# A change to a kernel

A Trainium2 kernel in raw Bass. Each change is traced through the code before it is run; then its result is given, and at the end why.

## The inputs

From the reference program:

~~~python
D_MODEL = 1024
BATCH = 1
SEQ = 512
DEPTH = 2
GRID_W = 64
EPS = 1e-6
ROPE_THETA = 10000.0
BLOCK = 128
A_HEADS = 4
A_DK = 128
A_DV = 128
A_CONV = 5
A_CHUNK = 64
A_CONV_CH = 2 * A_HEADS * A_DK + A_HEADS * A_DV
HD = 64
B_HEADS = 4
B_KV = 2
WINDOW = 128
C_HEADS = 4
C_KV = 2
PROJ_SIZES = (A_CONV_CH, A_HEADS * A_DV, 2 * A_HEADS, 2 * A_HEADS,
              B_HEADS * HD, B_KV * HD, B_KV * HD,
              C_HEADS * HD, C_KV * HD, C_KV * HD)
PROJ_DIM = 3088
MIX_WIDTH = A_HEADS * A_DV + B_HEADS * HD + C_HEADS * HD
N_EXPERTS = 16
CAP_FACTOR = 2
D_EXPERT = 1024
kernel_name = "hybrid_parallel_heads_ec_moe_encoder"
_drawn_inputs = setup_inputs
def setup_inputs(seed: int = 0) -> dict:
    key = jax.random.key(seed)
    ks = jax.random.split(key, 20)
    f32 = jnp.float32
    def nrm(k, shape, scale):
        return jax.random.normal(k, shape, f32) * scale
    x = nrm(ks[0], (BATCH, SEQ, D_MODEL), 1.0)
    norm1_g = 1.0 + nrm(ks[1], (DEPTH, D_MODEL), 0.02)
    w_in = nrm(ks[2], (DEPTH, D_MODEL, PROJ_DIM), D_MODEL ** -0.5)
    conv_w = nrm(ks[3], (DEPTH, A_CONV, A_CONV_CH), A_CONV ** -0.5)
    a_log = jnp.log(jax.random.uniform(ks[4], (DEPTH, 2, A_HEADS), f32, 1.0, 16.0))
    dt = jnp.exp(jax.random.uniform(ks[5], (DEPTH, 2, A_HEADS), f32, math.log(1e-3), math.log(1e-1)))
    dt_bias = dt + jnp.log(-jnp.expm1(-dt))
    a_norm_g = 1.0 + nrm(ks[6], (DEPTH, A_DV), 0.02)
    b_qnorm_g = 1.0 + nrm(ks[7], (DEPTH, HD), 0.02)
    b_knorm_g = 1.0 + nrm(ks[8], (DEPTH, HD), 0.02)
    b_sink = nrm(ks[9], (DEPTH, B_HEADS), 0.5)
    c_qnorm_g = 1.0 + nrm(ks[10], (DEPTH, HD), 0.02)
    c_knorm_g = 1.0 + nrm(ks[11], (DEPTH, HD), 0.02)
    w_out = nrm(ks[12], (DEPTH, MIX_WIDTH, D_MODEL), MIX_WIDTH ** -0.5)
    norm2_g = 1.0 + nrm(ks[13], (DEPTH, D_MODEL), 0.02)
    w_router = nrm(ks[14], (DEPTH, D_MODEL, N_EXPERTS), D_MODEL ** -0.5)
    w_gate = nrm(ks[15], (DEPTH, N_EXPERTS, D_MODEL, D_EXPERT), D_MODEL ** -0.5)
    w_up = nrm(ks[16], (DEPTH, N_EXPERTS, D_MODEL, D_EXPERT), D_MODEL ** -0.5)
    w_down = nrm(ks[17], (DEPTH, N_EXPERTS, D_EXPERT, D_MODEL), D_EXPERT ** -0.5)
    return {"x": x, "norm1_g": norm1_g, "w_in": w_in, "conv_w": conv_w,
            "a_log": a_log, "dt_bias": dt_bias, "a_norm_g": a_norm_g,
            "b_qnorm_g": b_qnorm_g, "b_knorm_g": b_knorm_g, "b_sink": b_sink,
            "c_qnorm_g": c_qnorm_g, "c_knorm_g": c_knorm_g, "w_out": w_out,
            "norm2_g": norm2_g, "w_router": w_router, "w_gate": w_gate,
            "w_up": w_up, "w_down": w_down}
def setup_inputs(seed=0):
    import zlib
    import numpy as np
    out = dict(_drawn_inputs(seed))
    spreads = {}
    factors = {'a_norm_g': 3.273,
     'b_qnorm_g': 8.0,
     'b_knorm_g': 8.0,
     'b_sink': 8.0,
     'c_qnorm_g': 8.0,
     'c_knorm_g': 8.0}
    for name, (base, spread) in spreads.items():
        noise = np.random.default_rng([zlib.crc32(name.encode()), seed]).standard_normal(out[name].shape)
        drawn = base * np.exp(spread * noise) if base else spread * noise
        out[name] = __import__('jax').numpy.asarray(drawn.astype(out[name].dtype))
    for name, factor in factors.items():
        out[name] = (out[name] * factor).astype(out[name].dtype)
    return out
~~~

## The kernel

This version passes the check below. Parts that the changes do not touch are left out, as marked.

~~~python
from contextlib import ExitStack
import numpy as np
import concourse.bass as bass
from concourse import mybir
ALU = mybir.AluOpType
ACT = mybir.ActivationFunctionType
F32 = mybir.dt.float32
F32R = mybir.dt.float32r
U32 = mybir.dt.uint32
AX = mybir.AxisListType.X
P = 128
EPS = 1e-6
LAYERS = 2
SEQ = 512
D = 1024
TT = SEQ // P
KD = D // P
HA = 4
# ... lines 19 to 24 left out
NE = 16
CAP = 2 * SEQ // NE
# ... lines 27 to 40 left out
SPLIT_M = 4
PAIRS = NE // 2
# ... lines 43 to 48 left out
CONST_COLS = dict(ident=P, cum=2 * P, level=7 * P, window=3 * P, cos=2 * TT * HD, sin=2 * TT * HD,
                  iota=SEQ, tokid=TT)
def constants():
# ... lines 52 to 61 left out
    def table(pos, dim):
        inv = f(10000.0) ** (-np.arange(0, dim, 2, dtype=f) / f(dim))
        ang = pos.astype(f)[:, None] * inv[None, :]
        sign = np.concatenate([-np.ones(dim // 2), np.ones(dim // 2)])
# ... lines 66 to 72 left out
    c["iota"] = np.broadcast_to(np.arange(SEQ), (P, SEQ))
# ... lines 74 to 84 left out
def bc(ap, axis, shape):
    return ap.unsqueeze(axis).to_broadcast(shape)
def bass_hybrid_encoder(nc, x, rows, cols, norm2, w_in, w_out, w_router, w_gate, w_up, w_down, consts, out):
    ctx = ExitStack()
    with ctx:
        def sem(name):
            return ctx.enter_context(nc.semaphore(name))
        def sb(name, shape, dt=F32, at=None):
            return (at or ctx).enter_context(nc.sbuf_tensor(name, shape, dt))
        X = sb("X", [P, TT, D])
        ident = sb("ident", [P, P])
        ones = sb("ones", [P, P])
# ... lines 97 to 109 left out
        QT, KT = (sb(n, [P, HA, SEQ], at=one) for n in ("QT", "KT"))
# ... lines 111 to 123 left out
        O = sb("O", [P, TT, HA, P], at=mixer)
# ... lines 125 to 133 left out
        S = sb("S", [P, 2, HA, P], at=mixer)
# ... lines 135 to 144 left out
        whi += [sb(f"whi{i}", [P, PIECE], F32R) for i in range(SPLIT, SPLIT_M)]
        wlo += [sb(f"wlo{i}", [P, PIECE], F32R) for i in range(SPLIT, SPLIT_M)]
        EH, EL = (sb(n, [P, TT, D], F32R) for n in ("EH", "EL"))
        idx_rows = sb("idx_rows", [P, (NE + 2) * CAP])
        sel = sb("sel", [P, TT, 2 * CAP], F32R)
        one = ExitStack()
        norm2_row = sb("norm2_row", [P, D], at=one)
        router = sb("router", [P, KD, NE], at=one)
        one.close()
        XE = sb("XE", [P, KD, 2, P], F32R)
        selT = sb("selT", [P, SEQ])
# ... lines 156 to 159 left out
        aff = sb("aff", [P, TT, NE], at=one)
        work = sb("work", [NE, SEQ], at=one)
        best = sb("best", [NE, CAP], at=one)
        best_at = sb("best_at", [NE, CAP], U32, at=one)
        twice = sb("twice", [NE, 2, 2, CAP], at=one)
        spread = sb("spread", [NE, NE, CAP], at=one)
        one.close()
        GU = sb("GU", [P, 2, DE])
        YT = sb("YT", [CAP, D])
        YE = sb("YE", [P, D])
# ... lines 170 to 172 left out
        SG = sb("SG", [P, DE // P, CAP])
        HM = sb("HM", [P, DE // P, CAP])
        HP = sb("HP", [P, DE // P, P], F32R)
        iota = sb("iota", [P, SEQ])
        tokid = sb("tokid", [P, TT])
        fold = sb("fold", [P, CAP])
        slot_tok = sb("slot_tok", [P, PAIRS])
        slot_gate = sb("slot_gate", [P, NE])
        gate_now = sb("gate_now", [P, 2])
        st2 = sb("st2", [P, 32])
        ps = ctx.enter_context(nc.psum_tensor("ps", [P, 8, 512], F32))
# ... lines 184 to 201 left out
        ssO, rsO = small(TT, HA), small(TT, HA)
# ... lines 203 to 211 left out
        s_init, ones_set, s_out = sem("s_init"), sem("ones_set"), sem("s_out")
        raw_full = [sem(f"raw_full{i}") for i in range(RAW_M)]
        par_in, const_in = sem("par_in"), sem("const_in")
        hi_done, lo_done, passes = sem("hi_done"), sem("lo_done"), sem("passes")
        x_sq, x_var, x_std, x_rstd, x_normed = (sem(n) for n in ("x_sq", "x_var", "x_std", "x_rstd", "x_normed"))
        xT_done, hT_hi, hT_lo = sem("xT_done"), sem("hT_hi"), sem("hT_lo")
        pad_set, proj_evac, tap0, conv_done, silu_done = (sem(n) for n in ("pad_set", "proj_evac", "tap0", "conv_done", "silu_done"))
        conv_step = sem("conv_step")
        tok_T, tok_evac, tok_sq, tok_ss = (sem(n) for n in ("tok_T", "tok_evac", "tok_sq", "tok_ss"))
        a_chain, v_chain, p_chain = sem("a_chain"), sem("v_chain"), sem("p_chain")
        qk_var, qk_std, qk_normed, back_T, back_evac = (sem(n) for n in ("qk_var", "qk_std", "qk_normed", "back_T", "back_evac"))
        gate_z, gate_e, gate_w, gate_ln, g_ready = (sem(n) for n in ("gate_z", "gate_e", "gate_w", "gate_ln", "g_ready"))
        cum_done, cum_evac, cum_diff, cum_exp = (sem(n) for n in ("cum_done", "cum_evac", "cum_diff", "cum_exp"))
        gu_ready, row_done, diff_done, dm_exp, eg_exp, masked, nt_base = (sem(n) for n in ("gu_ready", "row_done", "diff_done", "dm_exp", "eg_exp", "masked", "nt_base"))
        qk_done, kk_done, at_done, nt_done, qg_done, kgd_done = (sem(n) for n in ("qk_done", "kk_done", "at_done", "nt_done", "qg_done", "kgd_done"))
        nm_done, t0_done, t0_T, t0_evac = (sem(n) for n in ("nm_done", "t0_done", "t0_T", "t0_evac"))
        x_done, x_evac, y_done, t_new = (sem(n) for n in ("x_done", "x_evac", "y_done", "t_new"))
        w_done, w_evac, v_done, vn_done, o_done, o_evac = (sem(n) for n in ("w_done", "w_evac", "v_done", "vn_done", "o_done", "o_evac"))
        s_done, s_dec, s_new, s_zero = (sem(n) for n in ("s_done", "s_dec", "s_new", "s_zero"))
# ... lines 231 to 237 stand in the diff
        logit_done, logit_max, logit_exp, aff_done, affT_done, chosen, chosen_T, spread_done, rows_done, top_ready = (sem(n) for n in (
            "logit_done", "logit_max", "logit_exp", "aff_done", "affT_done", "chosen", "chosen_T", "spread_done", "rows_done", "top_ready"))
        m_hi, m_lo, m_lo_pool, m_pass = (sem(n) for n in ("m_hi", "m_lo", "m_lo_pool", "m_pass"))
        sel_done, selT_done, gathered, xe_evac = (sem(n) for n in ("sel_done", "selT_done", "gathered", "xe_evac"))
        gu_evac, folded, sg_done, hm_done, hp_hi, hp_lo = (sem(n) for n in ("gu_evac", "folded", "sg_done", "hm_done", "hp_hi", "hp_lo"))
        yt_done, ye_done, zeroed, scattered = (sem(n) for n in ("yt_done", "ye_done", "zeroed", "scattered"))
        slot_free = sem("slot_free")
# ... lines 245 to 317 left out
        def expert_rounds(eng, g, q):
            slot = q % RAW_M
            eng.wait_ge(raw_full[slot], (g * (TURN // RAW_M) + (q // RAW_M + 1 + (LOADS_A if slot < RAW_A else 0))) * 16)
            eng.wait_ge(m_pass, g * TURN + (q + 1))
            nc.scalar.activation(whi[q % SPLIT_M][:, :], raw[slot][:, :], ACT.Copy).then_inc(m_hi, 1)
        def expert_rests(eng, g, q):
            eng.wait_ge(m_hi, g * TURN + (q + 1))
            o, a, b = wlo[q % SPLIT_M][:, :], raw[q % RAW_M][:, :], whi[q % SPLIT_M][:, :]
# ... lines 326 to 329 left out
        with nc.Block() as block:
# ... lines 331 to 338 left out
            def _(pool):
                nc.gpsimd.memset(ones[:, :], 1.0).then_inc(ones_set, 1)
        with nc.Fori(0, LAYERS) as L:
            with nc.Block() as block:
                @block.sync
                def _(sp):
# ... lines 345 to 364 left out
                    sp.wait_ge(x_added, 8)
                    sp.dma_start(norm2_row[:, :], norm2[bass.ds(L, 1), :].to_broadcast([P, D])).then_inc(e_in, 16)
                    sp.dma_start(router[:, :, :], w_router[bass.ds(L, 1), :, :].rearrange("l (k p) e -> p (l k) e", p=P)).then_inc(e_in, 16)
                    for name, dst in (("iota", iota[:, :]), ("tokid", tokid[:, :])):
# ... lines 369 to 372 left out
                    def refill(g, q):
# ... lines 374 to 376 left out
                        sp.sem_inc(slot_free, 1)
# ... lines 378 to 384 left out
                def _(pe):
                    mm = nc.tensor.matmul
# ... lines 387 to 391 left out
                    def to_rows(part):
                        pe.wait_ge(silu_done, (8, 8, NQKV)[part])
                        for i in range(4 * part, 4 * part + 4):
# ... lines 395 to 401 left out
                            for h in range(HA):
                                src = (QT, KT, VD)[c][:, h, t * P:(t + 1) * P]
                                last = nc.tensor.transpose(ps[:, tok_bank(i), h * P:(h + 1) * P], src, ident[:, :])
                            last.then_inc(tok_T, 1)
                    for g in range(GROUPS):
                        for half in range(2):
# ... lines 408 to 416 left out
                            for t in range(4):
# ... lines 418 to 420 left out
                                for kk in range(4):
                                    k = 4 * half + kk
                                    for j, (w, h) in enumerate(((hi, HH), (lo, HH), (hi, HL))):
                                        flags = dict(start=half == 0 and kk == 0 and j == 0, stop=half == 1 and kk == 3 and j == 2)
                                        if g not in REST_OF:
                                            last = mm(ps[:, b, :], w[:, kk, t * P:(t + 1) * P], h[:, k, :], **flags)
                                        else:
                                            last = mm(ps[:, b, 0:RW], h[:, k, t * P:(t + 1) * P], w[:, kk, :], **flags)
# ... lines 429 to 433 left out
                    for d in range(2):
                        g = gdec[:, :, d * HA:(d + 1) * HA]
                        mm(ps[:, 3, d * 16:(d + 1) * 16], cum[:, d, :], g, start=True, stop=True)
                        last = mm(ps[:, 3, 32 + d * 16:48 + d * 16], ones[:, :], g, start=True, stop=True)
                    last.then_inc(cum_done, 1)
                    to_rows(2)
                    for i, (c, h) in enumerate((c, h) for c in (1, 0) for h in range(HA)):
# ... lines 441 to 445 left out
                        for t in range(TT):
                            src = (O, KN)[c][:, t, h, :]
# ... lines 448 to 450 left out
                    def row_sums(t, d):
# ... lines 452 to 457 left out
                        mm(ps[:, 4 * d + 3, :], ones[:, :], spare[d]["GU"][:, :, :].rearrange("p a b -> p (a b)"), start=True, stop=True).then_inc(row_done, 1)
                    def gram(t, d, rows_, read, done):
# ... lines 460 to 462 left out
                        for h in range(HA):
                            last = mm(ps[:, 4 * d + 3, h * P:(h + 1) * P], KT[:, h, tok], rows_[:, h, tok], start=True, stop=True)
# ... lines 465 to 475 left out
                    for d in range(2):
                        gram(0, d, QT, diff_done, qk_done)
# ... lines 478 to 481 left out
                    for t in range(TT):
                        for l in range(1, 7):
                            for d in range(2):
# ... lines 485 to 492 left out
                                for h in range(HA):
                                    last = mm(ps[:, b0, h * P:(h + 1) * P], B["NM"][:, h, :], B["T"][:, h, :], start=True, stop=True)
                                last.then_inc(x_done, 1)
                            if t < TT - 1:
                                for d in range(2):
                                    if l == 2:
                                        row_sums(t + 1, d)
                                    elif l == 3:
                                        gram(t + 1, d, QT, diff_done, qk_done)
                                    elif l == 5 + d:
                                        gram(t + 1, d, KT, at_done, kk_done)
                            for d in range(2):
# ... lines 505 to 508 left out
                                if l == 1 and t > 0:
                                    pe.wait_ge(vn_done, i - 1)
                                    pe.wait_ge(o_evac, i - 1)
                                if l < 6:
                                    for h in range(HA):
                                        mm(ps[:, b0 + 1, h * P:(h + 1) * P], B["TTr"][:, h, :], B["XS"][:, h, :], start=True, stop=True)
                                for h in range(HA):
                                    last = mm(ps[:, b0 + 2, h * P:(h + 1) * P], B["XS"][:, h, :], B["TTr"][:, h, :], start=True, stop=True)
                                last.then_inc(y_done, 1)
                        for d in range(2):
                            i = 2 * t + d
                            B, b0 = delta[d], 4 * d
                            tl = tile_of(d, t)
                            pe.wait_ge(t_new, 2 * ((6 * t + 5) * 2 + d + 1))
                            pe.wait_ge(kgd_done, 2 * (i + 1))
                            for h in range(HA):
                                last = mm(ps[:, b0, h * P:(h + 1) * P], B["KG"][:, h, :], B["TTr"][:, h, :], start=True, stop=True)
                            last.then_inc(w_done, 1)
                        for d in range(2):
                            i = 2 * t + d
                            B, b0 = delta[d], 4 * d
                            tl = tile_of(d, t)
# ... lines 531 to 536 left out
                            for h in range(HA):
                                mm(ps[:, b0 + 1, h * P:(h + 1) * P], B["TTr"][:, h, :], VN_[:, tl, h, :], start=True, stop=False)
                                last = mm(ps[:, b0 + 1, h * P:(h + 1) * P], B["WT"][:, h, :], S[:, d, h, :], start=False, stop=True)
                            last.then_inc(v_done, 1)
                        for d in range(2):
# ... lines 542 to 545 left out
                            for h in range(HA):
                                mm(ps[:, b0 + 2, h * P:(h + 1) * P], buf("QG", d, t)[:, h, :], S[:, d, h, :], start=True, stop=False)
                                last = mm(ps[:, b0 + 2, h * P:(h + 1) * P], buf("AT", d, t)[:, h, :], B["VN"][:, h, :], start=False, stop=True)
                            last.then_inc(o_done, 1)
                            if t < TT - 1:
                                pe.wait_ge(nt_done, i + 3)
                                for h in range(HA):
                                    last = mm(ps[:, b0 + 3, h * P:(h + 1) * P], B["KD"][:, h, :], B["VN"][:, h, :], start=True, stop=True)
# ... lines 554 to 557 left out
                    for t in range(TT):
                        if t == 0:
                            pe.wait_ge(rope_done, TT)
                            pe.wait_ge(o_evac, 8)
# ... lines 562 to 569 left out
                    def scores(u):
# ... lines 571 to 578 left out
                        for j, (a, b) in enumerate(((AQH, AQH), (AQL, AQH), (AQH, AQL))):
                            last = mm(ps[:, u % 3, 0:P * len(kts)], a[base:base + HD, 3 * s + h % 2, qt * P:(qt + 1) * P],
# ... lines 581 to 590 left out
                    def weighted(u):
# ... lines 592 to 596 left out
                        for j, kt in enumerate(kts):
                            v = AT0 + s * 512 + VOFF
                            last = mm(ps[:, 6 + (u // 4) % 2, h * P:(h + 1) * P], probT(u)[:, j * P:(j + 1) * P],
# ... lines 600 to 611 left out
                    for k in range(KD):
                        if k == 0:
                            pe.wait_ge(ob_evac, 2 * TT)
                            pe.wait_ge(oa_done, 1)
                        for t in range(TT):
                            src = O[:, t, k, :] if k < HA else OB[:, t, (k - HA) * P:(k - HA + 1) * P]
# ... lines 618 to 620 left out
                    for m in range(N_OUT):
# ... lines 622 to 624 left out
                        for b in range(8):
                            t, half = divmod(b, 2)
                            for kk in range(2):
                                for j, (w, h) in enumerate(((hi, MH), (lo, MH), (hi, ML))):
                                    last = mm(ps[:, b, :], h[:, 2 * m + kk, t * P:(t + 1) * P], w[:, kk, half * 512:(half + 1) * 512],
                                              start=m == 0 and kk == 0 and j == 0, stop=m == N_OUT - 1 and kk == 1 and j == 2)
                            last.then_inc(passes, 1)
                    def logits(t):
                        pe.wait_ge(hT2_evac, 2 * (t + 1))
# ... lines 634 to 639 stand in the diff
                        if t >= 2:
                            pe.wait_ge(hT2_evac, 2 * (t - 1))
                        for half in range(2):
                            for j in range(4):
                                k = 4 * half + j
                                last = nc.tensor.transpose(ps[:, 2 * (t % 2) + half, j * P:(j + 1) * P], hw[:, t % 2, k * P:(k + 1) * P], ident[:, :])
# ... lines 646 to 650 left out
                    for t in range(TT):
                        last = nc.tensor.transpose(ps[0:NE, 5, t * P:(t + 1) * P], aff[:, t, :], ident[:, :])
                    last.then_inc(affT_done, 1)
                    pe.wait_ge(chosen, 1)
                    for j in range(2):
                        last = nc.tensor.transpose(ps[:, 6, j * NE:(j + 1) * NE], twice[:, j, :, :].rearrange("p a b -> p (a b)"), ident[0:NE, 0:NE])
# ... lines 657 to 671 stand in the diff
                                at = 128 * (2 * (k % 2) + z)
                                copies = 2 if at < 384 else 1
                                o = ps[:, k // 2, at:at + copies * P].rearrange("p (c s) -> p c s", c=copies)
                                for t in range(TT):
                                    last = mm(o, h[:, t, k * P:(k + 1) * P], bc(sel[:, t, :], 1, [P, copies, P]), start=t == 0, stop=t == TT - 1)
                        last.then_inc(gathered, 1)
                    def scatter(ns):
                        for n in ns:
                            t, half = divmod(n, 2)
                            mm(ps[:, 4 + n % 4, :], selT[:, t * P:(t + 1) * P], YE[:, half * 512:(half + 1) * 512], start=True, stop=True).then_inc(scattered, 1)
# ... lines 682 to 687 stand in the diff
                                q = 4 * block + j
                                wait_split(pe, g, q)
                                for kk in range(2):
                                    k = 2 * j + kk
                                    for half in range(2):
                                        for z, w in enumerate((whi, wlo)):
                                            last = mm(ps[:, bank + half, :], lhs(k), two(w[q % SPLIT_M])[:, kk, half * 512:(half + 1) * 512],
                                                      start=k == 0 and z == 0, stop=k == KD - 1 and z == 1)
                                last.then_inc(m_pass, 1)
                        def folds(j):
                            for f in range(DE // P):
                                last = mm(ps[:, 4 + j, f * CAP:(f + 1) * CAP], GU[:, j, f * P:(f + 1) * P], fold[:, :], start=True, stop=True)
# ... lines 700 to 710 left out
                        pe.wait_ge(ye_done, g * 2 + 2)
                        pe.wait_ge(selT_done, g + 1)
# ... lines 713 to 715 left out
                        pe.wait_ge(x_added, g * 8 + 12)
# ... lines 717 to 721 left out
                        pe.wait_ge(x_added, g * 8 + 16)
# ... lines 723 to 735 left out
                        pe.wait_ge(ye_done, g * 2 + 3)
# ... lines 737 to 739 left out
                    pe.wait_ge(ye_done, PAIRS * 2 + 2)
                    pe.wait_ge(selT_done, PAIRS + 1)
                    scatter(range(4))
                    pe.wait_ge(x_added, PAIRS * 8 + 12)
                    scatter(range(4, 8))
                @block.scalar
                def _(act):
# ... lines 747 to 757 left out
                    def silu(ct):
                        dst = (QT, KT, VD)[ct // 4][:, ct % 4, :]
                        act.wait_ge(conv_done, ct + 1)
                        A(dst, dst, ACT.Silu).then_inc(silu_done, 1)
                    def rows_in(i):
                        c, t = TOK[i]
                        act.wait_ge(tok_T, i + 1)
                        A((O, KN, VN_)[c][:, t, :, :], ps[:, tok_bank(i), :].rearrange("p (a b) -> p a b", b=P), ACT.Copy).then_inc(tok_evac, 1)
# ... lines 766 to 770 left out
                    for g in range(GROUPS):
# ... lines 772 to 781 left out
                        if g == FIRST_QKV:
                            act.wait_ge(r_var, 1)
# ... lines 784 to 789 left out
                        for t in range(4):
# ... lines 791 to 801 left out
                            A((QT, KT, VD)[c][:, t, :], XP[:, ct % 2, 0:SEQ], ACT.Copy, scale=cw[:, ct, 0:1]).then_inc(tap0, 1)
# ... lines 803 to 805 left out
                    A(PR[:, :, Z0:Z0 + 512], PR[:, :, Z0:Z0 + 512], ACT.Silu).then_inc(z_silu, 1)
# ... lines 807 to 813 left out
                    for i in range(8):
                        c, h = 1 - i // HA, i % HA
                        act.wait_ge(back_T, i + 1)
                        A((QT, KT)[c][:, h, :], ps[:, i, :], ACT.Copy).then_inc(back_evac, 1)
# ... lines 818 to 869 left out
                    act.wait_ge(oa_var, 1)
                    A(rsO[:, :, :], ssO[:, :, :], ACT.Sqrt).then_inc(oa_std, 1)
# ... lines 872 to 905 left out
                    for t in range(TT):
                        act.wait_ge(x_added, 2 * t + 2)
# ... lines 908 to 916 left out
                              ps[:, 2 * (t % 2) + half, :].rearrange("p (a b) -> p a b", b=P), ACT.Copy).then_inc(hT2_evac, 1)
                    act.wait_ge(logit_max, 1)
                    A(aff[:, :, :], aff[:, :, :], ACT.Exp).then_inc(logit_exp, 1)
                    def tokens_in(i, part):
                        act.wait_ge(gathered, i * 2 + (part + 1))
                        for e in range(2):
# ... lines 923 to 929 stand in the diff
                            A(GU[:, j, :], ps[:, 2 * j:2 * j + 2, :].rearrange("p a b -> p (a b)"), ACT.Copy).then_inc(gu_evac, 1)
                        def gate(n):
                            act.wait_ge(folded, g * 4 + (2 * n + 1))
                            A(SG[:, :, :], ps[:, 4, :].rearrange("p (a b) -> p a b", b=CAP), ACT.Silu).then_inc(sg_done, 1)
                        def hidden_hi(n):
                            act.wait_ge(hm_done, g * 2 + (n + 1))
                            A(HP[:, :, 0:CAP], HM[:, :, :], ACT.Copy).then_inc(hp_hi, 1)
# ... lines 937 to 943 stand in the diff
                            expert_rounds(act, g, q)
                            for work_ in after.get(q, ()):
                                work_()
                    act.wait_ge(m_pass, PAIRS * TURN + SPLIT_M)
                    A(YT[:, :], ps[CAP:P, 6:8, :].rearrange("p a b -> p (a b)"), ACT.Copy, scale=gate_now[CAP:P, 1:2]).then_inc(yt_done, 1)
                @block.vector
                def _(dve):
                    V = nc.vector
                    chained = [0]
                    def step(ins):
                        chained[0] += 1
                        ins.then_inc(v_chain, 1)
                        dve.wait_ge(v_chain, chained[0])
# ... lines 957 to 959 left out
                    step(V.reciprocal(rs1[:, :], rs1[:, :]))
# ... lines 961 to 968 left out
                    def head_sums(i):
                        c, t = TOK[i]
                        dve.wait_ge(tok_sq, i + 1)
                        V.reduce_sum(ssA[:, c, t, :], sq_rows(i), axis=AX).then_inc(tok_ss, 1)
                    steps = 0
                    for g in range(GROUPS):
# ... lines 975 to 977 left out
                        if g == GROUPS - 1:
                            for i in range(4):
                                head_sums(i)
                        if g == 1:
                            dve.wait_ge(proj_evac, 4)
                            dve.wait_ge(par_in, 32)
                            step(V.tensor_tensor(zb[:, :, :], PR[:, :, BA0 + 8:BA0 + 16], bc(dt_b, 1, [P, TT, 8]), ALU.add))
                            V.scalar_tensor_tensor(tb[:, :, :], zb[:, :, :], -1.0, zb[:, :, :], ALU.mult, ALU.max).then_inc(gate_z, 1)
                            dve.wait_ge(gate_e, 3)
                            step(V.tensor_scalar(beta[:, :, :], beta[:, :, :], 1.0, None, ALU.add))
# ... lines 988 to 990 left out
                            step(V.scalar_tensor_tensor(eb[:, :, :], tb[:, :, :], -1.0, eb[:, :, :], ALU.add, ALU.subtract))
                            dve.wait_ge(gate_ln, 1)
                            step(V.reciprocal(tb[:, :, :], tb[:, :, :]))
                            step(V.tensor_tensor(eb[:, :, :], eb[:, :, :], tb[:, :, :], ALU.mult))
                            step(V.tensor_tensor(lb[:, :, :], lb[:, :, :], eb[:, :, :], ALU.subtract))
                            step(V.scalar_tensor_tensor(zb[:, :, :], zb[:, :, :], 0.0, lb[:, :, :], ALU.max, ALU.add))
                            V.scalar_tensor_tensor(gdec[:, :, :], zb[:, :, :], -1.0, bc(ea[:, :], 1, [P, TT, 8]), ALU.mult, ALU.mult).then_inc(g_ready, 1)
                        if g == FIRST_QKV:
                            for t in range(TT):
                                dve.wait_ge(r_sq, t + 1)
                                V.reduce_sum(ssR[:, t, :], squares(t).rearrange("p (a b) -> p a b", b=HD), axis=AX).then_inc(r_ss, 1)
                            dve.wait_ge(r_ss, TT)
                            V.tensor_scalar(ssR[:, :, :], ssR[:, :, :], 1.0 / HD, EPS, ALU.mult, ALU.add).then_inc(r_var, 1)
                            dve.wait_ge(r_std, 1)
                            V.reciprocal(rsR[:, :, :], rsR[:, :, :]).then_inc(r_scale, 1)
                        if g not in REST_OF:
                            for t in range(4):
                                ct = 4 * (g - FIRST_QKV) + t
                                y = (QT, KT, VD)[g - FIRST_QKV][:, t, :]
                                dve.wait_ge(tap0, ct + 1)
                                for j in range(1, 5):
                                    ins = V.scalar_tensor_tensor(y, XP[:, ct % 2, j:j + SEQ], cw[:, ct, j:j + 1], y, ALU.mult, ALU.add)
                                    if j < 4:
                                        steps += 1
                                        ins.then_inc(conv_step, 1)
# ... lines 1016 to 1029 stand in the diff
                    step(V.reciprocal(rsA[:, :, :, :], rsA[:, :, :, :]))
                    step(V.tensor_scalar(rsA[:, 0, :, :], rsA[:, 0, :, :], float(P) ** -0.5, None, ALU.mult))
                    dve.wait_ge(tok_evac, 8)
                    for c, t in TOK[0:8]:
                        dst = (O, KN)[c][:, t, :, :]
                        V.tensor_tensor(dst, dst, bc(rsA[:, c, t, :], 2, [P, HA, P]), ALU.mult).then_inc(qk_normed, 1)
                    def differences(t, d):
# ... lines 1037 to 1056 left out
                    def q_decayed(t, d):
# ... lines 1058 to 1060 left out
                        V.tensor_tensor(buf("QG", d, t), buf("QG", d, t), QT[:, :, tok], ALU.mult).then_inc(qg_done, 1)
                    def start(t, d):
                        i = 2 * t + d
                        dve.wait_ge(nm_done, 14 * t + d + 1)
                        if t > 0:
                            dve.wait_ge(v_done, i - 1)
                        V.tensor_tensor(delta[d]["TTr"][:, :, :], bc(ident[:, :], 1, [P, HA, P]), delta[d]["NM"][:, :, :], ALU.subtract).then_inc(t0_done, 1)
                    def state(t, d):
                        i = 2 * t + d
# ... lines 1070 to 1075 stand in the diff
                    for t in range(TT):
                        for l in range(1, 7):
# ... lines 1078 to 1083 stand in the diff
                                    differences(t + 1, 1)
                                elif l == 3:
                                    q_decayed(t + 1, 0)
                                    q_decayed(t + 1, 1)
                                elif l == 4:
                                    inner(t + 1, 0)
# ... lines 1090 to 1104 left out
                        for d in range(2):
                            i = 2 * t + d
                            B, b0 = delta[d], 4 * d
                            tl = tile_of(d, t)
# ... lines 1109 to 1111 left out
                            V.tensor_tensor(B["VN"][:, :, :], ps[:, b0 + 1, :].rearrange("p (a b) -> p a b", b=P),
                                            bc(beta[:, tl, d * HA:(d + 1) * HA], 2, [P, HA, P]), ALU.mult).then_inc(vn_done, 1)
# ... lines 1114 to 1116 left out
                        for d in range(2):
                            i = 2 * t + d
                            B, b0 = delta[d], 4 * d
                            tl = tile_of(d, t)
                            dve.wait_ge(o_done, i + 1)
                            o = ps[:, b0 + 2, :].rearrange("p (a b) -> p a b", b=P)
                            if t < TT // 2:
                                if i == 0:
                                    dve.wait_ge(back_T, 8)
                                V.tensor_copy(O[:, tl, :, :], o).then_inc(o_evac, 1)
# ... lines 1127 to 1137 stand in the diff
                        dve.wait_ge(aq_evac, i + 1)
                        c = (slice(None), slice(3 * half, 3 * half + 3), slice(t * P, (t + 1) * P))
                        V.tensor_tensor(AQL[c], ps[:, 4 + 2 * (t % 2) + half, 0:3 * P].rearrange("p (a b) -> p a b", b=P), AQH[c], ALU.subtract).then_inc(aq_lo, 1)
                    O3 = O[:, :, :, :].rearrange("p t h c -> p (t h) c")
                    def delta_norm(stage):
                        if stage == 0:
                            dve.wait_ge(oa_std, 1)
                            step(V.reciprocal(rsO[:, :, :], rsO[:, :, :]))
                            step(V.tensor_tensor(O3, O3, bc(rsO[:, :, :].rearrange("p a b -> p (a b)"), 2, [P, TT * HA, P]), ALU.mult))
                        elif stage == 1:
                            step(V.tensor_tensor(O3, O3, bc(a_norm, 1, [P, TT * HA, P]), ALU.mult))
                        else:
                            dve.wait_ge(z_silu, 1)
                            V.tensor_tensor(O[:, :, :, :].rearrange("p t h c -> p t (h c)"), O[:, :, :, :].rearrange("p t h c -> p t (h c)"),
                                            PR[:, :, Z0:Z0 + 512], ALU.mult).then_inc(oa_done, 1)
                    step(V.tensor_scalar(nsink[:, :], sink, -1.0, None, ALU.mult))
                    def finish(G):
# ... lines 1155 to 1157 left out
                        if s == 0:
                            dve.wait_ge(sink_exp, qt + 1)
                            step(V.tensor_tensor(rinv[:, r, :], psumS[:, r, :], esk[:, r, :], ALU.add))
                            step(V.reciprocal(rinv[:, r, :], rinv[:, r, :]))
                        else:
                            step(V.reciprocal(rinv[:, r, :], psumS[:, r, :]))
# ... lines 1164 to 1169 left out
                    for u, (s, qt, h) in enumerate(UNITS):
# ... lines 1171 to 1182 left out
                        step(V.reduce_max(rmax[:, u % 3:u % 3 + 1], src, axis=AX))
# ... lines 1184 to 1203 left out
                    for b in range(8):
# ... lines 1205 to 1207 left out
                        V.tensor_tensor(xs, xs, ps[:, b, :], ALU.add).then_inc(x_added, 1)
# ... lines 1209 to 1212 left out
                    step(V.reciprocal(st2[:, 4:8], st2[:, 4:8]))
# ... lines 1214 to 1219 left out
                            dve.wait_ge(e_lo, t - 1)
                        V.scalar_tensor_tensor(hw[:, t % 2, :], X[:, t, :], st2[:, 4 + t:5 + t], norm2_row[:, :], ALU.mult, ALU.mult).then_inc(h_done, 1)
                        if t:
                            low_part(t - 1)
                    low_part(TT - 1)
                    dve.wait_ge(logit_done, 1)
# ... lines 1226 to 1231 stand in the diff
                    V.tensor_tensor(aff[:, :, :], aff[:, :, :], bc(st2[:, 12:16], 2, [P, TT, NE]), ALU.mult).then_inc(aff_done, 1)
                    dve.wait_ge(affT_done, 1)
                    step(V.tensor_copy(work[:, :], ps[0:NE, 5, :]))
                    for r in range(CAP // 8):
                        b = slice(8 * r, 8 * r + 8)
                        step(V.max(best[:, b], work[:, :]))
                        step(V.max_index(best_at[:, b], best[:, b], work[:, :]))
                        if r < CAP // 8 - 1:
                            step(V.match_replace(work[:, :], best[:, b], work[:, :], -1.0))
                    step(V.tensor_copy(twice[:, 0, 0, :], best_at[:, :]))
                    V.tensor_copy(twice[:, 0, 1, :], twice[:, 0, 0, :])
                    V.tensor_copy(twice[:, 1, :, :], bc(best[:, :], 1, [NE, 2, CAP])).then_inc(chosen, 1)
                    V.tensor_tensor(spread[:, :, :], bc(twice[:, 0, 0, :], 1, [NE, NE, CAP]), bc(ident[0:NE, 0:NE], 2, [NE, NE, CAP]), ALU.mult).then_inc(spread_done, 1)
                    dve.wait_ge(chosen_T, 1)
                    pair = ps[:, 6, 0:NE].rearrange("p (g e) -> p g e", e=2)
                    V.tensor_copy(slot_tok[0:CAP, :], pair[0:CAP, :, 0])
# ... lines 1248 to 1266 stand in the diff
                            dve.wait_ge(scattered, g * 8 + (n + 1))
                            xs = X[:, t, half * 512:(half + 1) * 512]
                            V.tensor_tensor(xs, xs, ps[:, 4 + n % 4, :], ALU.add).then_inc(x_added, 1)
                    with dve.Fori(0, PAIRS) as g:
                        def hidden(n):
                            dve.wait_ge(sg_done, g * 2 + (n + 1))
                            dve.wait_ge(folded, g * 4 + (2 * n + 2))
                            V.tensor_tensor(HM[:, :, :], SG[:, :, :], ps[:, 5, :].rearrange("p (a b) -> p a b", b=CAP), ALU.mult).then_inc(hm_done, 1)
                        def hidden_lo(n):
                            dve.wait_ge(hp_hi, g * 2 + (n + 1))
                            V.tensor_tensor(HP[:, :, CAP:P], HM[:, :, :], HP[:, :, 0:CAP], ALU.subtract).then_inc(hp_lo, 1)
                        def output(n):
                            dve.wait_ge(yt_done, g * 2 + (2 - n))
# ... lines 1280 to 1285 stand in the diff
                            V.tensor_scalar(selT[:, :], iota[:, :], slot_tok[:, bass.ds(g, 1)], None, ALU.is_equal).then_inc(selT_done, 1)
                        def last_pair():
                            output(1)
                            dve.wait_ge(ye_done, g * 2 + 2)
                            V.tensor_copy(gate_now[:, :], slot_gate[:, bass.ds(g * 2, 2)])
                        after = {1: [last_pair], 5: [lambda: to_tokens(g, (0, 1))], 6: [lambda: to_tokens(g, (2, 3))],
                                 9: [lambda: to_tokens(g, (4, 5))], 10: [lambda: to_tokens(g, (6, 7)), tokens_of_slots],
                                 13: [lambda: hidden(0), lambda: hidden_lo(0)], 15: [next_choice], 18: [lambda: output(0)],
                                 22: [lambda: hidden(1), lambda: hidden_lo(1)]}
                        for q in range(TURN):
                            if not by_pool(q):
                                expert_rests(dve, g, q)
                            for work_ in after.get(q, ()):
                                work_()
                    dve.wait_ge(yt_done, PAIRS * 2 + 1)
                    V.scalar_tensor_tensor(YE[CAP:P, :], ps[0:CAP, 6:8, :].rearrange("p a b -> p (a b)"),
                                           gate_now[0:CAP, 1:2], YT[:, :], ALU.mult, ALU.add).then_inc(ye_done, 1)
                    to_tokens(PAIRS, range(8))
                @block.gpsimd
                def _(pool):
                    G = nc.gpsimd
                    chained = [0]
                    def step(ins):
                        chained[0] += 1
                        ins.then_inc(p_chain, 1)
                        pool.wait_ge(p_chain, chained[0])
# ... lines 1312 to 1324 left out
                    pool.wait_ge(r_scale, 1)
                    pool.wait_ge(gain_set, 1)
                    pool.wait_ge(const_in, 5 * 16)
                    for t in range(TT):
                        step(G.tensor_tensor(qk(t), qk(t), bc(rsR[:, t, :].rearrange("p (s a) -> p s a", s=2), 3, [P, 2, 6, HD]), ALU.mult))
                        step(G.tensor_tensor(qk(t), qk(t), GN[:, :, :].rearrange("p (s a) b -> p s a b", s=2), ALU.mult))
# ... lines 1331 to 1345 left out
                        step(last)
# ... lines 1347 to 1390 left out
                    def k_decayed(t, d):
                        i = 2 * t + d
                        tl = tile_of(d, t)
# ... lines 1394 to 1399 left out
                        G.tensor_tensor(B["KG"][:, :, :], KN[:, tl, :, :], bc(egc[:, d, tl, :], 2, [P, HA, P]), ALU.mult).then_inc(kgd_done, 1)
                        G.tensor_tensor(B["KD"][:, :, :], KN[:, tl, :, :], bc(kdc[:, d, tl, :], 2, [P, HA, P]), ALU.mult).then_inc(kgd_done, 1)
# ... lines 1402 to 1424 left out
                    pool.wait_ge(x_added, 8)
                    G.tensor_tensor(fold[:, :], ident[:, 0:CAP], ident[:, CAP:P], ALU.add).then_inc(fold_set, 1)
# ... lines 1427 to 1462 left out
~~~

## The check

Each version is built for the chip and then run in the instruction-level simulator with its race detector on. The run must end, and the outputs must be finite and agree with the reference within bounds. A version can fail by a data race, a semaphore race, a deadlock, NaN or inf, wrong values, a read of memory that it has not written, or a refusal by the build. The simulator fills memory that was never written with NaN and refuses most reads of bytes that still belong to an earlier tile.

## Change 1, to the kernel above

~~~diff
--- before.py
+++ after.py
@@ -231,7 +231,7 @@
         r_sq, r_ss, r_std, rope_done, aq_T, aq_evac, aq_lo, gain_set = (sem(n) for n in ("r_sq", "r_ss", "r_std", "rope_done", "aq_T", "aq_evac", "aq_lo", "gain_set"))
         score_done, win_done, max_done, prob_done, pT_done, pT_evac, pv_done, ob_evac = (sem(n) for n in ("score_done", "win_done", "max_done", "prob_done", "pT_done", "pT_evac", "pv_done", "ob_evac"))
         sink_in, sink_exp = sem("sink_in"), sem("sink_exp")
-        oa_var, oa_std, z_silu, oa_done, r_var, r_scale = (sem(n) for n in ("oa_var", "oa_std", "z_silu", "oa_done", "r_var", "r_scale"))
+        oa_var, oa_std, o_sums, z_silu, oa_done, r_var, r_scale = (sem(n) for n in ("oa_var", "oa_std", "o_sums", "z_silu", "oa_done", "r_var", "r_scale"))
         mix_T, mix_hi, mix_lo, x_added = (sem(n) for n in ("mix_T", "mix_hi", "mix_lo", "x_added"))
         e_in, fold_set, e_sq, e_var, e_std, h_done, e_hi, e_lo, hT2_done, hT2_evac = (sem(n) for n in (
             "e_in", "fold_set", "e_sq", "e_var", "e_std", "h_done", "e_hi", "e_lo", "hT2_done", "hT2_evac"))
@@ -634,6 +634,8 @@
                         for k in range(KD):
                             last = mm(ps[:, 4, t * NE:(t + 1) * NE], HT[:, k, t * P:(t + 1) * P], router[:, k, :], start=k == 0, stop=k == KD - 1)
                         return last
+                    pe.wait_ge(x_added, 8)
+                    pe.sem_inc(m_pass, SPLIT_M)
                     pe.wait_ge(e_in, 64)
                     for t in range(TT):
                         pe.wait_ge(h_done, t + 1)
@@ -657,15 +659,8 @@
                     last.then_inc(chosen_T, 1)
                     pe.wait_ge(spread_done, 1)
                     for j in range(2):
-                        last = mm(ps[:, j, :], ones[0:NE, :], spread[:, 8 * j:8 * j + 8, :].rearrange("p a b -> p (a b)"), start=True, stop=True)
-                    last.then_inc(rows_done, 1)
+                        mm(ps[:, 4 + j, :], ones[0:NE, :], spread[:, 8 * j:8 * j + 8, :].rearrange("p a b -> p (a b)"), start=True, stop=True).then_inc(rows_done, 1)
                     pe.wait_ge(fold_set, 1)
-                    pe.wait_ge(top_ready, 1)
-                    pe.sem_inc(m_pass, SPLIT_M)
-                    pe.wait_ge(selT_done, 1)
-                    pe.wait_ge(ye_done, 1)
-                    for half in range(2):
-                        mm(ps[:, 6 + half, :], selT[:, 0:P], YE[:, 0:512], start=True, stop=True).then_inc(zeroed, 1)
                     def gather(part):
                         for k in range(4 * part, 4 * part + 4):
                             for z, h in enumerate((EH, EL)):
@@ -682,6 +677,11 @@
                     pe.wait_ge(sel_done, 1)
                     gather(0)
                     gather(1)
+                    pe.wait_ge(selT_done, 1)
+                    pe.wait_ge(ye_done, 1)
+                    pe.wait_ge(top_ready, 2)
+                    for half in range(2):
+                        mm(ps[:, 6 + half, :], selT[:, 0:P], YE[:, 0:512], start=True, stop=True).then_inc(zeroed, 1)
                     with pe.Fori(0, PAIRS) as g:
                         def times(block, js, bank, lhs):
                             for j in js:
@@ -923,7 +923,6 @@
                             last = A(XE[:, 4 * part:4 * part + 4, e, :].rearrange("p k (z c) -> p k z c", z=2),
                                      ps[:, 2 * part:2 * part + 2, :].rearrange("p b (k z e c) -> p (b k) z e c", k=2, z=2, e=2)[:, :, :, e, :], ACT.Copy)
                         last.then_inc(xe_evac, 1)
-                    act.wait_ge(zeroed, 2)
                     with act.Fori(0, PAIRS) as g:
                         def rows_out(j, block):
                             act.wait_ge(m_pass, g * TURN + (SPLIT_M + 4 * block + 4))
@@ -937,7 +936,7 @@
                         def low_share(n, passed):
                             act.wait_ge(m_pass, g * TURN + (SPLIT_M + passed))
                             A(YT[:, :], ps[CAP:P, 6:8, :].rearrange("p a b -> p (a b)"), ACT.Copy, scale=gate_now[CAP:P, n:n + 1]).then_inc(yt_done, 1)
-                        after = {1: [lambda: tokens_in(g, 0), lambda: tokens_in(g, 1), lambda: low_share(1, 0)], 6: [lambda: rows_out(0, 0)], 10: [lambda: rows_out(1, 1)],
+                        after = {1: [lambda: tokens_in(g, 0), lambda: tokens_in(g, 1), lambda: act.wait_ge(zeroed, 2), lambda: low_share(1, 0)], 6: [lambda: rows_out(0, 0)], 10: [lambda: rows_out(1, 1)],
                                  13: [lambda: gate(0), lambda: hidden_hi(0)], 14: [lambda: rows_out(0, 2)], 18: [lambda: low_share(0, 16)],
                                  22: [lambda: rows_out(1, 4)], 23: [lambda: gate(1), lambda: hidden_hi(1)]}
                         for q in range(TURN):
@@ -1016,14 +1015,15 @@
                                         dve.wait_ge(conv_step, steps)
                                     else:
                                         ins.then_inc(conv_done, 1)
-                    for i in range(4, 8):
-                        head_sums(i)
+                    head_sums(4)
                     dve.wait_ge(cum_done, 1)
                     four = dict(b=TT, c=HA)
                     V.tensor_copy(gcc[:, :, :, :], ps[:, 3, 0:32].rearrange("p (a b c) -> p a b c", **four))
                     V.tensor_copy(gll[:, :, :, :], ps[:, 3, 32:64].rearrange("p (a b c) -> p a b c", **four)).then_inc(cum_evac, 1)
                     dve.wait_ge(cum_evac, 1)
                     V.tensor_tensor(kdc[:, :, :, :], gll[:, :, :, :], gcc[:, :, :, :], ALU.subtract).then_inc(cum_diff, 1)
+                    for i in range(5, 8):
+                        head_sums(i)
                     dve.wait_ge(tok_ss, 8)
                     V.tensor_scalar(ssA[:, :, :, :], ssA[:, :, :, :], EPS, None, ALU.add).then_inc(qk_var, 1)
                     dve.wait_ge(qk_std, 1)
@@ -1070,6 +1070,14 @@
                         dve.wait_ge(s_done, i + 1)
                         dve.wait_ge(s_dec, i + 1)
                         V.tensor_tensor(S[:, d, :, :], S[:, d, :, :], bank_heads(4 * d + 3), ALU.add).then_inc(s_new, 1)
+                    def out_squares(tiles):
+                        dve.wait_ge(o_evac, 8 if 0 in tiles else 6)
+                        for tl in tiles:
+                            last = V.tensor_tensor(QT[:, tl, :].rearrange("p (a b) -> p a b", b=P), O[:, tl, :, :], O[:, tl, :, :], ALU.mult)
+                        step(last)
+                        for tl in tiles:
+                            last = V.reduce_sum(ssO[:, tl, :], QT[:, tl, :].rearrange("p (a b) -> p a b", b=P), axis=AX)
+                        last.then_inc(o_sums, 1)
                     for stage in (differences, inner, strict, start, q_decayed):
                         for d in range(2):
                             stage(0, d)
@@ -1078,6 +1086,8 @@
                             if l == 1 and t > 0:
                                 for d in range(2):
                                     state(t - 1, d)
+                            if t == TT - 1 and l == 3:
+                                out_squares((1, 2))
                             if t < TT - 1:
                                 if l == 2:
                                     differences(t + 1, 0)
@@ -1127,11 +1137,8 @@
                             else:
                                 dve.wait_ge(o_evac, 4)
                                 V.tensor_tensor(O[:, tl, :, :], O[:, tl, :, :], o, ALU.add).then_inc(o_evac, 1)
-                    dve.wait_ge(o_evac, 8)
-                    sq = QT[:, :, :].rearrange("p a b -> p (a b)")
-                    flatO = O[:, :, :, :].rearrange("p t h c -> p (t h c)")
-                    step(V.tensor_tensor(sq, flatO, flatO, ALU.mult))
-                    step(V.reduce_sum(ssO[:, :, :].rearrange("p a b -> p (a b)"), sq.rearrange("p (a b) -> p a b", b=P), axis=AX))
+                    out_squares((0, 3))
+                    dve.wait_ge(o_sums, 2)
                     V.tensor_scalar(ssO[:, :, :], ssO[:, :, :], 1.0 / P, EPS, ALU.mult, ALU.add).then_inc(oa_var, 1)
                     for i in range(2 * TT):
                         t, half = divmod(i, 2)
@@ -1226,6 +1233,10 @@
                     lg = ps[:, 4, 0:TT * NE].rearrange("p (a b) -> p a b", b=NE)
                     step(V.reduce_max(st2[:, 8:12], lg, axis=AX))
                     V.tensor_tensor(aff[:, :, :], lg, bc(st2[:, 8:12], 2, [P, TT, NE]), ALU.subtract).then_inc(logit_max, 1)
+                    V.tensor_scalar(selT[:, :], iota[:, :], -1.0, None, ALU.is_equal).then_inc(selT_done, 1)
+                    for half in range(2):
+                        last = V.tensor_scalar(YE[:, half * 512:(half + 1) * 512], iota[:, :], -1.0, None, ALU.is_equal)
+                    last.then_inc(ye_done, 1)
                     dve.wait_ge(logit_exp, 1)
                     step(V.reduce_sum(st2[:, 12:16], aff[:, :, :], axis=AX))
                     step(V.reciprocal(st2[:, 12:16], st2[:, 12:16]))
@@ -1248,19 +1259,17 @@
                     V.tensor_copy(slot_tok[CAP:P, :], pair[CAP:P, :, 1])
                     V.tensor_copy(slot_gate[:, :], ps[:, 6, NE:2 * NE])
                     dve.wait_ge(rows_done, 1)
-                    V.tensor_copy(idx_rows[:, NE * CAP:], ps[:, 0, 0:2 * CAP])
-                    V.tensor_copy(idx_rows[:, 0:NE * CAP], ps[:, 0:2, :].rearrange("p a b -> p (a b)")).then_inc(top_ready, 1)
+                    V.tensor_copy(gate_now[:, :], ps[:, 6, NE:NE + 2])
+                    V.tensor_copy(idx_rows[:, 0:512], ps[:, 4, :]).then_inc(top_ready, 1)
                     dve.wait_ge(top_ready, 1)
                     def choose(columns):
                         for t in range(TT):
                             last = V.tensor_scalar(sel[:, t, :], idx_rows[:, columns], tokid[:, t:t + 1], None, ALU.is_equal)
                         last.then_inc(sel_done, 1)
                     choose(slice(0, 2 * CAP))
-                    V.tensor_copy(gate_now[:, :], slot_gate[:, 0:2])
-                    V.tensor_scalar(selT[:, :], iota[:, :], -1.0, None, ALU.is_equal).then_inc(selT_done, 1)
-                    for half in range(2):
-                        last = V.tensor_scalar(YE[:, half * 512:(half + 1) * 512], iota[:, :], -1.0, None, ALU.is_equal)
-                    last.then_inc(ye_done, 1)
+                    dve.wait_ge(rows_done, 2)
+                    V.tensor_copy(idx_rows[:, NE * CAP:], ps[:, 4, 0:2 * CAP])
+                    V.tensor_copy(idx_rows[:, 512:NE * CAP], ps[:, 5, :]).then_inc(top_ready, 1)
                     def to_tokens(g, ns):
                         for n in ns:
                             t, half = divmod(n, 2)
@@ -1280,6 +1289,7 @@
                             V.scalar_tensor_tensor(YE[n * CAP:(n + 1) * CAP, :], ps[0:CAP, 6:8, :].rearrange("p a b -> p (a b)"),
                                                    gate_now[0:CAP, n:n + 1], YT[:, :], ALU.mult, ALU.add).then_inc(ye_done, 1)
                         def next_choice():
+                            dve.wait_ge(top_ready, 2)
                             dve.wait_ge(gathered, g * 2 + 2)
                             choose(bass.ds(g * P + P, P))
                         def tokens_of_slots():
~~~

### Trace

1. Hunks in order.
- Sems: `o_sums` is new.
- PE: `m_pass` += `SPLIT_M` (4) moves from after `top_ready` to after `x_added` ≥ 8.
- PE: the row matmuls go to banks 4 and 5 instead of 0 and 1, with `rows_done` raised per matmul. The waits on `top_ready` 1, `selT_done` and `ye_done` and the zeroing matmuls leave this place.
- PE: after `gather(0)`, `gather(1)` come waits on `selT_done` 1, `ye_done` 1 and `top_ready` 2, then zeroing of banks 6 and 7.
- ACT: the `zeroed` wait moves from before the loop into `after[1]`.
- DVE: `head_sums(5..7)` moves behind the `cum` block.
- DVE: `out_squares` runs for tiles (1, 2) at t=3, l=3 and for (0, 3) after the loop. It touches `QT`, `O`, `ssO`.
- DVE: `selT` and `YE` are zeroed right after `logit_max`.
- DVE: `gate_now` comes from bank 6; `idx_rows` is copied in two parts with two `top_ready` increments; `next_choice` waits `top_ready` 2.

2. Early `m_pass`. The wait it frees is `eng.wait_ge(m_pass, g * TURN + (q + 1))`: at g=0, q=0..3 it needs 1..4, so ACT may now write `whi[0..3]` as soon as it reaches its loop. Could the output projection still be reading them? PE increments only after `x_added` ≥ 8, which DVE raises by reading all eight finished accumulations. TensorE matmuls complete in program order, so every read of `hi`/`lo` is over. The increment is a sequencer instruction, and the Trainium skill's PSUM page warns that such an increment does not wait for earlier engine work; here the preceding wait supplies the completion. `wlo` writers wait on `m_hi`, so they follow.

3. Another `m_pass` reader is `low_share(1, 0)`, needing 0+4+0 = 4, now met long before banks 6 and 7 are zeroed. ACT order at q=1 is `tokens_in` 0, `tokens_in` 1, `wait_ge(zeroed, 2)`, `low_share`. The new wait covers bank 6/7. For `gate_now[CAP:P, 1:2]`: `zeroed` follows PE's `top_ready` ≥ 2, and DVE writes `gate_now` before both `top_ready` increments. In later trips `zeroed` stays at 2 and the m_pass term grows with g. `rows_out(0, 0)` needs 8, so it still waits on real matmuls.

4. `tokens_in` now runs before `zeroed`. It writes `XE`, which follows `one.close()` and may overlie `norm2_row` and `router`. It waits for `gathered`; PE's logits precede the gather in its queue, and DVE's `norm2_row` reads precede `sel_done`. Both owners are finished.

5. Row matmuls in banks 4 and 5. Bank 4 held `lg`, bank 5 the transposed affinities. PE waits `spread_done`, after DVE's `reduce_max`, the subtraction and `step(V.tensor_copy(work...))`. No reader remains. DVE reads bank 4 after `rows_done` ≥ 1 while PE may write bank 5: different banks, no collision. Bank 5 is read after `rows_done` ≥ 2. DVE's bank-6 reads follow `chosen_T`.

6. Gather before `top_ready` 2. It writes banks 0..3, last used by the hidden transposes, evacuated under `hT2_evac`; `logits(3)` waits `hT2_evac` 8. It needs `sel`: DVE counts `sel_done` after `choose(slice(0, 128))`, which needs only `idx_rows[:, 0:512]`, written before `top_ready` 1 and waited for. `EH`/`EL` are complete because DVE passed `low_part(TT - 1)` earlier in its stream.

7. `idx_rows` coverage: 0:512 from bank 4, 512:1024 from bank 5, 1024:1152 from bank 4 columns 0:128. The same 1152 values as before. `next_choice` reads g·128+128: at g=0 128..256, at g=3 512..640, at g=7 1024..1152. `top_ready` ≥ 2 covers all, with the 1024 copy earlier in DVE's FIFO than the incrementing one.

8. Would scatter or folds overwrite banks 4 or 5 while DVE copies? PE enters its loop only after `top_ready` ≥ 2. The zeroing of bank 6 follows the same wait, hence DVE's `slot_tok`, `slot_gate` and `gate_now` reads. `gate_now` from `ps[:, 6, NE:NE + 2]` equals `slot_gate[:, 0:2]`; one PSUM input, legal for VectorE.

9. Cycle check there: PE waits `sel_done` (DVE needs `rows_done` 1, already issued), then `top_ready` 2 (DVE needs `rows_done` 2, also issued). ACT q=0 and q=1 need `m_pass` 1 and 2 and raw loads. Nothing waits backwards.

10. Early `selT`/`YE`. `iota` must be loaded: DVE passed `logit_done`, and PE passed `e_in` ≥ 64 before its logits. `selT` lies 8192 bytes past `XE`'s start, beyond the 4608 bytes of `norm2_row` and `router`. Does `YE` overlie something live? If the `one` block starts with `aff`, its tensors total 256+2048+256+256+1024+4096 = 7936 bytes, under `GU`'s 8192. Lines 156-159 are left out and may put more in front. A buffer of the logit phase under `YE` is finished at `logit_done`. `aff` under `YE` would hurt, which printed lines do not show.

11. Counts: `selT_done` and `ye_done` each still get one initial increment, so `g * 2 + 2` and `g + 1` are unchanged.

12. `out_squares((1, 2))`. Forward direction takes tiles 0,1,2,3, backward 3,2,1,0. t=1 copies tiles 1 and 2, t=2 adds to 2 and 1, giving `o_evac` = 6. At t=3 only tiles 3 and 0 get written. So both are final, and `wait_ge(o_evac, 6)` orders it.

13. It overwrites `QT[:, 1:3, :]`, heads 1 and 2 over all tokens. Who still reads `QT` at t=3? `q_decayed(t + 1, d)` runs last at t=2, on DVE itself. `gram(t + 1, d, QT, ...)` runs last at t=2, l=3 on PE, ahead of the t=2 `o_done` matmuls; DVE waited `o_done` 6 before the t=2 add. In-order matmul completion closes the write-after-read. `gram(..., KT, ...)` does not take `QT`.

14. Shapes: `QT[:, tl, :]` is [P, 512] seen as [P, 4, 128], equal to `O[:, tl]`; the sum lands in `ssO[:, tl, :]` [P, 4]. `step(last)` waits for the multiplies before the reductions. The second call waits `o_evac` 8; then `o_sums` ≥ 2 precedes the mean. The Trainium skill's Vector page says the drain does not make a same-engine read-after-write safe; the two waits supply it. `step` counts at trace time in plain Python loops, so `v_chain` agrees.

15. `head_sums`. DVE now waits `cum_done` with sums 5..7 outstanding. `cum` needs `g_ready`, raised by DVE at g=1. A cycle would need PE, before its cum matmuls, to depend on `tok_ss` ≥ 6. The printed PE lines wait on `silu_done`; the maker of `tok_sq` and its slot reuse are left out. `cum_diff` still precedes `qk_var`, and `tok_ss` 8 is still awaited.

16. Weighing. No printed line leaves an access unordered or a value altered. The riskiest new access is the early write into `QT` at t=3, closed by DVE's earlier `o_done` wait behind the last Q gram. The residual doubt lies in the left-out squares rotation of step 15 and the layout of step 10. The forecast is a pass.

Verdict before the run: it passes the check (chance of passing: 82 in 100).

### Result

The version passed the check.

## Why change 1 passed

A near version failed with a data race:

~~~text
RaceCondition: Single-core race (core 0)
READ(slot_gate) without proper synchronization with prior op WRITE(slot_gate) which is DVE instruction #495, but this READ is only synchronized with DVE instructions through #492.
Prior Instruction I-5707 : DVE TensorCopy out=[dt.float32@slot_gate_set:[[16, 128], [1, 16]]] in=[dt.float32@ps_set+3088:[[4096, 128], [1, 16]]] 
Current Instruction I-5709 : DVE TensorCopy wait:S[rows_done]>=1 out=[dt.float32@gate_now_set:[[2, 128], [1, 2]]] in=[dt.float32@slot_gate_set:[[16, 128], [1, 2]]] 
~~~

From that version to this one:

~~~diff
--- before.py
+++ after.py
@@ -1260,5 +1260,5 @@
                     V.tensor_copy(slot_gate[:, :], ps[:, 6, NE:2 * NE])
                     dve.wait_ge(rows_done, 1)
-                    V.tensor_copy(gate_now[:, :], slot_gate[:, 0:2])
+                    V.tensor_copy(gate_now[:, :], ps[:, 6, NE:NE + 2])
                     V.tensor_copy(idx_rows[:, 0:512], ps[:, 4, :]).then_inc(top_ready, 1)
                     dve.wait_ge(top_ready, 1)
~~~

The easiest place to break was the moved load of `gate_now`. The version takes it straight from PSUM: `V.tensor_copy(gate_now[:, :], ps[:, 6, NE:NE + 2])`. Those bytes were written by PE's transposes, and DVE has already passed `dve.wait_ge(chosen_T, 1)`, so the read is ordered after its writer.

The near version read `slot_gate[:, 0:2]` instead. Its message names the pair: I-5707, which copies `ps` into `slot_gate`, and I-5709, which copies `slot_gate` into `gate_now`. Both are DVE instructions, and the only wait on the second is `rows_done` ≥ 1, a PE increment that says nothing about the earlier DVE write. The message says the read was synchronized only through #492 while the write is #495. The Vector engine page states the same rule for the chip: the DRAIN does not make a same-engine read-after-write safe.

In the kernel before the change the same copy of `slot_gate` stood after `dve.wait_ge(top_ready, 1)`, whose increment comes from a later DVE copy; that wait protected it. Moving the copy in front of that increment loses the protection, and changing the source to bank 6 removes the need for it. Bank 6 is zeroed only after PE's `top_ready` ≥ 2, so the source is not overwritten early.

The trace in hindsight. Step 8 reached the deciding lines: it equated `ps[:, 6, NE:NE + 2]` with `slot_gate[:, 0:2]` and ordered bank 6's zeroing, but did not say that reading `slot_gate` at that place would be an unordered DVE read-after-write. The rule itself appears only in step 14, for `out_squares`.

Steps 10 and 15 rested on left-out lines: the layout ahead of `aff`, and the reuse of the squares slots. The pass settles both doubts for the simulator: no race or deadlock came from the early `YE` write or the delayed `head_sums`.

To carry over. When a Vector copy is moved ahead of a semaphore wait, check whether that wait ordered it after an earlier Vector write of its source; a wait on another engine's increment does not do so unless that increment itself follows the write.
